# A change to a kernel

A Trainium2 kernel in Tile. Each change is traced through the code before it is run; then its result is given, and at the end why.

## The inputs

From the reference program:

~~~python
D_MODEL = 2048
BATCH = 1
SEQ = 256
DEPTH = 2
MIX_WIDTH = D_MODEL
HY_WIDTH = MIX_WIDTH // 2
HY_ORDER = 2
HY_DIRS = 2
HY_EMB = 33
HY_BANDS = (HY_EMB - 1) // 2
HY_FFN = 64
HY_RATE_MIN = 3.07
HY_RATE_MAX = 15.35
SHORT_CONV = 3
GLA_WIDTH = MIX_WIDTH - HY_WIDTH
GLA_HEADS = 4
GLA_DK = GLA_WIDTH // (2 * GLA_HEADS)
GLA_DV = GLA_WIDTH // GLA_HEADS
GLA_RANK = 16
GLA_TAU = 16.0
GLA_CHUNK = 64
RW_HEAD = 64
RW_HEADS = D_MODEL // RW_HEAD
RW_DECAY_LORA = 96
RW_ICLR_LORA = 96
RW_GATE_LORA = 256
RW_LOG_DECAY_MAX = 0.606531
RW_GN_EPS = 64e-5
D_FF = 4 * D_MODEL
NORM_EPS = 1e-6
N_EVEN = (DEPTH + 1) // 2
N_ODD = DEPTH // 2
PROJ_SPLITS = (3 * HY_WIDTH, GLA_HEADS * GLA_DK, GLA_HEADS * GLA_DK, GLA_WIDTH, GLA_WIDTH, GLA_RANK, GLA_RANK)
IN_WIDTH = sum(PROJ_SPLITS)
kernel_name = 'hybrid_hyena_gla_rwkv7_encoder'
_first_inputs = setup_inputs
~~~

The reference program's inputs, by name, type and shape:

~~~text
x: float32 [1, 256, 2048]
c: float32 [1, 2048]
mix_norm_g: float32 [1, 2048]
mix_ada_w: float32 [1, 2048, 6144]
mix_ada_b: float32 [1, 6144]
ab_w_in: float32 [1, 2048, 6176]
ab_w_out: float32 [1, 2048, 2048]
hy_conv_w: float32 [1, 3, 3072]
hy_conv_b: float32 [1, 3072]
hy_ffn_w1: float32 [1, 33, 64]
hy_ffn_b1: float32 [1, 64]
hy_freq1: float32 [1, 64]
hy_ffn_w2: float32 [1, 64, 64]
hy_ffn_b2: float32 [1, 64]
hy_freq2: float32 [1, 64]
hy_ffn_w3: float32 [1, 64, 4096]
hy_decay: float32 [1, 4096]
hy_skip: float32 [1, 2, 1024]
gla_up: float32 [1, 2, 16, 512]
gla_up_b: float32 [1, 2, 512]
gla_norm_g: float32 [1, 1024]
tm_norm_g: float32 [1, 2048]
tm_ada_w: float32 [1, 2048, 6144]
tm_ada_b: float32 [1, 6144]
rw_mu: float32 [1, 6, 2048]
rw_w_r: float32 [1, 2048, 2048]
rw_w_k: float32 [1, 2048, 2048]
rw_w_v: float32 [1, 2048, 2048]
rw_w0: float32 [1, 2, 2048]
rw_w1: float32 [1, 2, 2048, 96]
rw_w2: float32 [1, 2, 96, 2048]
rw_a0: float32 [1, 2, 2048]
rw_a1: float32 [1, 2, 2048, 96]
rw_a2: float32 [1, 2, 96, 2048]
rw_g1: float32 [1, 2048, 256]
rw_g2: float32 [1, 256, 2048]
rw_k_k: float32 [1, 2048]
rw_k_a: float32 [1, 2048]
rw_r_k: float32 [1, 32, 64]
rw_gn_g: float32 [1, 2048]
rw_gn_b: float32 [1, 2048]
rw_w_o: float32 [1, 2048, 2048]
ffn_norm_g: float32 [2, 2048]
ffn_ada_w: float32 [2, 2048, 6144]
ffn_ada_b: float32 [2, 6144]
ffn_w1: float32 [2, 2048, 8192]
ffn_w2: float32 [2, 8192, 2048]
final_norm_g: float32 [2048]
~~~

## The kernel

This version passes the check below. Parts that the changes do not touch are left out, as marked.

~~~python
# ... lines 1 to 5 stand in the diff
F32 = mybir.dt.float32
F32R = mybir.dt.float32r
AF = mybir.ActivationFunctionType
ALU = mybir.AluOpType
AX = mybir.AxisListType
PSUM = bass.MemoryType.PSUM
P = 128
T = 256
D = 2048
KT = D // P
NB = 512
KG = 4
FF = 8192
EPS = 1e-6
SUBS = ("mix", "f0", "tm", "f1")
# ... lines 21 to 27 stand in the diff
def _cols(v):
    return np.asarray(v).reshape(-1, P).T
class _Pack:
    def __init__(self):
        self.parts, self.at, self.n = [], {}, 0
    def add(self, name, a):
        full = np.zeros((P, a.shape[1]), np.float32)
        full[: a.shape[0]] = a
        self.parts.append(full)
        self.at[name] = (self.n, a.shape[1])
# ... lines 38 to 40 left out
def _hyena_constants():
# ... lines 42 to 47 left out
    kim = f[:, T : T + P].copy()
    kre = f[:, :P].copy()
# ... lines 50 to 54 left out
    tiles = lambda a: np.concatenate(np.split(a, a.shape[0] // P, axis=0), axis=1).astype(np.float32)
# ... lines 56 to 63 left out
    same = (i[:, None] // c) == (i[None, :] // c)
# ... lines 65 to 75 left out
def _rwkv_constants():
    o = {}
    for d in range(2):
        st = _block_tri(64, True, d == 1)
# ... lines 80 to 92 left out
def layout(i):
    a = {}
    a["x"] = np.asarray(i["x"])[0]
    rows = lambda w: np.asarray(w).T.reshape(3 * KT, P, 2, D // 2)
# ... lines 97 to 175 left out
    a["fg"] = np.asarray(i["final_norm_g"]).reshape(1, D)
    a = {k: np.ascontiguousarray(v, dtype=v.dtype) for k, v in a.items()}
    return a, {**pk.at, "hc": hk.at, "rc": rk.at, "rc1": rk1.at}
class Build:
    def __init__(self, ctx, tc, A, out, at, stages=None, dbg=None):
        self.ctx, self.tc, self.nc, self.A, self.out, self.at = ctx, tc, tc.nc, A, out, at
        self.stages = stages or SUBS + ("final",)
        self.dbg = dbg or {}
        self.n = 0
        self.label = "io"
    def name(self, s="t"):
        self.n += 1
        return f"{self.label}_{s}_{self.n}"
    def t(self, pool, shape, tag, bufs=None, dt=F32):
        return pool.tile(list(shape), dt, name=self.name(tag), tag=tag, bufs=bufs)
    def pool(self, ctx, name, bufs=1, **kw):
        return ctx.enter_context(self.tc.tile_pool(name=name, bufs=bufs, **kw))
    def dump(self, key, ap):
        if key in self.dbg:
            self.nc.sync.dma_start(self.dbg[key], ap)
    def run(self):
        nc, ctx, A = self.nc, self.ctx, self.A
        self.const = self.pool(ctx, "const")
        self.wp = self.pool(ctx, "wp", bufs=3)
# ... lines 200 to 205 stand in the diff
        self.ps = self.pool(ctx, "ps", bufs=4, space=PSUM)
        npv = A["pv"].shape[1]
        self.pv = self.t(self.const, [P, npv], "pv")
        nc.sync.dma_start(self.pv, A["pv"])
        self.xstack = ctx.enter_context(ExitStack())
        self.ones = self.t(self.const, [P, P], "ones")
        nc.vector.memset(self.ones, 1.0)
        self.ident = self.v("ident")
        self.s = self.t(self.const, [P, D], "s")
        nc.sync.dma_start(self.s, A["c"].partition_broadcast(P))
        for b in range(4):
            u, sb = self.t(self.tmp, [P, NB], "u"), self.s[:, b * NB : (b + 1) * NB]
            nc.scalar.activation(u, sb, AF.Tanh, scale=0.5)
            nc.vector.tensor_scalar(u, u, 0.5, 0.5, ALU.mult, ALU.add)
            nc.vector.tensor_tensor(sb, sb, u, ALU.mult)
        self.ada_left = {(s, i): KT for s in self.stages if s in SUBS for i in range(3)}
        self.ada_next, self.ada_sum, self.ada_out, self.ada_done = [], {}, {}, {}
        self.label = self.stages[0]
        if self.stages[0] != "mix":
            self.load_x()
        for s in SUBS:
            if s in self.stages:
                self.label = s
                self.rate = RATE[s]
                if s[0] == "f":
                    self.ffn(s)
                elif s == "mix":
                    self.mix()
                else:
                    self.rwkv()
        self.final()
    def load_x(self):
        self.open_x(self.A["x"].rearrange("(j p) d -> p j d", p=P))
        self.ssq = self.t(self.small, [P, 2, 4], "ssq")
# ... lines 240 to 251 stand in the diff
    def ada_load(self):
        left, s = self.ada_left, self.label
        todo = [(s, 2)] if not left.get((s, 0)) and not left.get((s, 1)) else []
        if s == "mix" and left.get((s, 0)) != left.get((s, 1)):
            todo = [(s, 1)]
        todo += [(q, i) for q in SUBS for i in range(2)]
        for u in todo:
            if left.get(u):
                w = self.t(self.wp, [P, 2, D // 2], "w")
                i = KT - left[u]
                self.nc.sync.dma_start(w, self.A["ada_" + u[0]][u[1] * KT + i])
                left[u] -= 1
                return [*u, i, w, 0]
    def bg(self, n=1):
        for _ in range(n):
            while len(self.ada_next) < 2:
                u = self.ada_load()
                if u is None:
                    break
                self.ada_next.append(u)
# ... lines 272 to 279 left out
    def bg_gen(self, n):
        for _ in range(n):
            if self.bg():
                yield 1
    def need(self, s, third, i=KT - 1):
        while self.ada_done.get((s, third), -1) < i:
            assert self.bg()
        return self.ada_out[(s, third)]
    def ada_half(self, s, third, i, w, j):
        nc, V = self.nc, self.nc.vector
        u = (s, third)
        if i == 0 and j == 0:
            self.ada_sum[u] = self.t(self.small, [P, 2, KT], "as", bufs=4)
            self.ada_out[u] = self.t(self.small, [P, KT], f"ss{third}")
        a, r = self.ada_sum[u], self.ada_out[u]
        V.scalar_tensor_tensor(w[:, j], w[:, j], 1.0, self.s[:, j * (D // 2) : (j + 1) * (D // 2)], ALU.mult, ALU.mult, accum_out=a[:, j, i : i + 1])
        group = 2 if s == "mix" and third < 2 else 4
        if j == 0 or (i + 1) % group:
            return
        c = slice(i + 1 - group, i + 1)
        V.tensor_tensor(r[:, c], a[:, 0, c], a[:, 1, c], ALU.add)
        V.tensor_tensor(r[:, c], r[:, c], self.v(f"ab_{s}")[:, third * KT :][:, c], ALU.add)
# ... lines 302 to 316 stand in the diff
    def rstd(self, total, n, eps, shape):
        nc = self.nc
        v = self.t(self.small, shape, "rv")
        nc.vector.tensor_scalar(v, total, 1.0 / n, eps, ALU.mult, ALU.add)
# ... lines 321 to 329 left out
    def row_rstd(self):
        nc = self.nc
        tot = self.t(self.small, [P, 2], "tot")
        nc.vector.tensor_reduce(tot, self.ssq, AX.X, ALU.add)
        return self.rstd(tot, D, EPS, [P, 2])
    def norm_t(self, s, split=True):
        h, step = self.norm_steps(s, split)
        for k2 in range(KT // 2):
            step(k2)
        return (lambda k: [a[:, k % 8, :] for a in h[k // 8]]) if split else h
    def norm_steps(self, s, split=True):
        nc = self.nc
        r = self.row_rstd()
        dg = self.t(self.small, [P, 2, P], "dg", bufs=1)
        for j in range(2):
            nc.vector.tensor_scalar(dg[:, j, :], self.ident, r[:, j : j + 1], None, ALU.mult)
        if split:
            h = [[self.t(self.hp, [P, KT // 2, T], "h", dt=F32R) for _ in range(2)] for _ in range(2)]
# ... lines 348 to 373 left out
    def split(self, a, hi, lo, eng=None):
        self.nc.scalar.copy(hi, a)
        (eng or self.nc.vector).tensor_tensor(lo, a, hi, ALU.subtract)
    def parts(self, w, nj=2):
        n = w.shape[1]
        for i in range(0, n, n // 2):
            a = w[:, i : i + n // 2]
            wh, wl = [self.t(self.ws, [P, n // 2, w.shape[2]], t, dt=F32R) for t in ("wh", "wl")]
# ... lines 382 to 384 left out
    def load(self, name, n, g, pools):
        p = pools[self.n % len(pools)]
        w = self.t(p, [P, KG, NB], "w")
        self.nc.sync.dma_start(w, self.A[name][n, g])
        self.due += self.rate
        while self.due >= 1.0:
            self.due -= 1.0
            self.bg()
        return w
    def prod(self, out, l, r, start, stop):
        mm = self.nc.tensor.matmul
        mm(out, lhsT=l[0], rhs=r[0], start=start, stop=False)
        mm(out, lhsT=l[0], rhs=r[1], start=False, stop=False)
        mm(out, lhsT=l[1], rhs=r[0], start=False, stop=stop)
    def feat_tiles(self, pt, k0, w, act):
        for j, wh, wl in w:
            k = k0 + j
            for q in range(4):
                c = slice(q * P, (q + 1) * P)
                self.prod(pt[q // 2][:, q % 2, :], (wh[:, c], wl[:, c]), act(k), k == 0 and q % 2 == 0, k == KT - 1 and q % 2 == 1)
    def feat_block(self, name, n, act, pools):
        pt = [self.t(self.mm, [P, 2, T], "mm") for _ in range(2)]
        for g in range(KT // KG):
            self.feat_tiles(pt, g * KG, self.parts(self.load(name, n, g, pools)), act)
        return pt
    def tok_block(self, name, n, ks, act, pools, pt=None):
        pt = pt or [self.t(self.mm, [P, NB], "mm") for _ in range(2)]
        for g in range(ks[0] // KG, ks[1] // KG):
            w = self.load(name, n, g, pools)
            for j, wh, wl in self.parts(w):
                k = g * KG + j
                hi, lo = act(k)
                for m in range(2):
                    c = slice(m * P, (m + 1) * P)
                    self.prod(pt[m], (hi[:, c], lo[:, c]), (wh, wl), k == ks[0], k == ks[1] - 1)
# ... lines 420 to 432 stand in the diff
    def hc(self, name):
        o, n = self.at["hc"][name]
        return self.hcv[:, o : o + n]
    def sine(self, ps, b, f):
        nc = self.nc
        pool = self.tmp
        y = self.t(pool, [64, T], "u")
        nc.vector.tensor_scalar(y, ps, self.hc(b)[:64], self.hc(f)[:64], ALU.add, ALU.mult)
# ... lines 441 to 452 left out
    def filters(self, bp, spec):
        nc, A = self.nc, self.A
        ps = self.t(self.ps, [64, T], "ps")
        nc.tensor.matmul(ps, lhsT=self.hc("hy_w1")[:33], rhs=self.hc("zT")[:33], start=True, stop=True)
        f = self.sine(ps, "hy_ffn_b1", "hy_freq1")
        ps = self.t(self.ps, [64, T], "ps")
        nc.tensor.matmul(ps, lhsT=self.hc("hy_w2")[:64], rhs=f, start=True, stop=True)
        f = self.sine(ps, "hy_ffn_b2", "hy_freq2")
        F, Fi, Fa = self.hc("F"), self.hc("Fim0"), self.hc("Fa0")
        yield 1
        for o in range(2):
            fil = []
            for d in range(2):
# ... lines 466 to 472 left out
                for tt in range(2):
                    q = self.t(bp, [P, 1024], "b")
                    nc.scalar.activation(q, dk, AF.Exp, scale=self.hc("nt")[:, tt : tt + 1])
                    for b in range(2):
                        sl = slice(b * NB, (b + 1) * NB)
# ... lines 478 to 495 left out
            for b in range(2):
                sl = slice(b * NB, (b + 1) * NB)
# ... lines 498 to 510 left out
    def spectral(self, bp, src, k, cb):
        nc = self.nc
        F = self.hc("F")
        sl = slice(cb * NB, (cb + 1) * NB)
# ... lines 515 to 533 left out
    def short_conv(self, bp, pt, n):
        nc = self.nc
        u = self.t(bp, [P, 4, T], "b")
        for q in range(4):
            c = n * 4 + q
            w = [self.v(f"cw{j}")[:, c : c + 1] for j in range(3)]
            src = pt[q // 2][:, q % 2, :]
# ... lines 541 to 557 left out
    def hyena(self, bp, yp, spec, lhs, cb, first):
# ... lines 559 to 561 left out
        k0 = self.spectrum(spec, 0)
# ... lines 563 to 581 left out
    def gla(self, bp, yp, lhs):
        nc, A = self.nc, self.A
# ... lines 584 to 589 left out
        for k, wh, wl in self.parts(wlr):
# ... lines 591 to 645 left out
        for tt in range(2):
            aa = [att[:, tt, :], self.t(self.tmp, [P, NB], "u")]
            for d in range(2):
                pt = self.t(self.ps, [P, H, P], "ps")
                for h in range(H):
                    sl = slice(tt * P, (tt + 1) * P)
# ... lines 652 to 654 left out
        S = {}
        for step in range(3):
            for d in range(2):
                c = step if d == 0 else 3 - step
                nxt = c + 1 if d == 0 else c - 1
                rows = slice((c % 2) * 64, (c % 2) * 64 + 64)
# ... lines 661 to 679 left out
        for tt in range(2):
# ... lines 681 to 700 left out
            for h in range(H):
                sl = slice(h * T, (h + 1) * T)
# ... lines 703 to 713 left out
    def mix(self):
        nc = self.nc
        with ExitStack() as st:
            self.lp = self.pool(st, "lp")
            bp = self.pool(st, "bp", bufs=13, reuse_waits="tile")
# ... lines 719 to 730 left out
            for k2 in range(KT // 2):
                ws = {}
# ... lines 733 to 747 left out
            yp = self.pool(st, "yp", bufs=4, reuse_waits="tile")
            y = [self.hyena(bp, yp, spec, lhs, cb, first) for cb in range(2)]
            y += self.gla(bp, yp, lhs)
            yh = [[self.t(self.hp, [P, KT // 2, T], "h", dt=F32R) for _ in range(2)] for _ in range(2)]
            for i in range(4):
                if "y" in self.dbg:
                    nc.sync.dma_start(self.dbg["y"][:, 4 * i : 4 * i + 4, :], y[i])
                for q in range(0, 4, 2):
                    c = slice(i % 2 * 4 + q, i % 2 * 4 + q + 2)
                    self.split(y[i][:, q : q + 2, :], *(a[:, c, :] for a in yh[i // 2]))
            yl = lambda k: [a[:, k % 8, :] for a in yh[k // 8]]
        self.open_x(self.A["x"].rearrange("(j p) d -> p j d", p=P))
        for n in range(4):
            pt = self.tok_block("w_out", n, (0, KT), yl, [self.wp])
            self.residual("mix", n, pt)
# ... lines 763 to 767 left out
    def pt(self, shape):
        if self.npt is not None:
            self.npt += 1
        return self.t(self.ps, shape, "ps") if self.npt is None or self.npt % 2 else self.t(self.mm, shape, "mm")
    def weave(self, *streams):
        live = [[0.0, *g] if len(g) == 3 else [0.0, *g, 0] for g in streams if g[0] is not None]
        while live:
            s = min(live, key=lambda s: (s[0] + 0.5) / s[2])
            s[0] += 1
            if s[3]:
                with self.tc.high_priority(s[3]):
                    done = next(s[1], None) is None
            else:
# ... lines 781 to 786 stand in the diff
                yield 1
    def inv_sqrt(self, v, pool, tag, bufs=None):
        nc = self.nc
        r, q = (self.t(pool, list(v.shape), tag, bufs=bufs) for _ in range(2))
        nc.scalar.activation(r, v, AF.Ln)
        nc.scalar.activation(r, r, AF.Exp, scale=-0.5)
        nc.vector.scalar_tensor_tensor(q, r, -0.5, r, ALU.mult, ALU.mult)
        nc.vector.tensor_tensor(q, q, v, ALU.mult)
# ... lines 795 to 803 stand in the diff
        def ahead(i):
# ... lines 805 to 815 stand in the diff
        for i in range(tiles // 2):
            x, v = nxt
            if 2 * i + 2 < tiles:
                nxt = ahead(i + 1)
            for k in range(2):
                yield 2 * i + k, [a[:, k, :] for a in x], [a[:, k, :] for a in v]
    def rwkv_linear(self, name, n, j, out):
        steps = self.stream(name, n, self.xd[j], KT)
        yield next(steps)
        pt = [self.t(self.mm, [P, 2, T], "mm") for _ in range(2)]
# ... lines 826 to 832 stand in the diff
            self.nc.scalar.copy(out[:, 2 * q : 2 * q + 2, :], pt[q])
        yield 1
    def in_turn(self, gens, lead):
        for i, g in enumerate(gens):
            n = 18 if i == 0 else 17
            for j in range(n):
                if j == n - lead and i + 1 < len(gens):
                    next(gens[i + 1])
# ... lines 841 to 857 stand in the diff
        self.ab = [tc.dram_tile([P, 2304], F32, name=f"ab{p}") for p in range(16)]
# ... lines 859 to 865 stand in the diff
            self.pc = self.t(kp, [P, 16, 2, 4], "pc")
            self.ksc = self.t(kp, [P, 2, KT], "ksc")
            nc.vector.tensor_scalar(self.ksc[:, 0, :], self.v("ka"), 0.5, None, ALU.mult)
            nc.vector.tensor_scalar(self.ksc[:, 1, :], self.v("ka"), -0.5, 1.0, ALU.mult, ALU.add)
            vp = self.pool(st, "vp", reuse_waits="tile")
            vt = {}
            def values(n, pool):
                def tiles():
                    vt[n] = self.t(pool, [P, 4, T], "v")
# ... lines 875 to 881 stand in the diff
                self.rcv[n] = self.t(pool, [P, A[n].shape[1]], n)
                nc.scalar.dma_start(self.rcv[n], A[n])
            self.hw = self.t(rk, [97, 2, T], "hw")
            self.ha = self.t(rk, [97, 2, T], "ha")
            kr = {}
            def keys(n):
                k, r = (self.t(rk, [P, 4, T], t, bufs=2) for t in ("k", "r"))
                kr[n] = [r, k]
                yield from self.rwkv_linear("rw_k", n, 2, lambda: k)
                kr[n] += self.norm_keys(rk, n, k)
            mains = [g for n in range(4) for g in (keys(n), self.rwkv_linear("rw_r", n, 0, lambda n=n: kr[n][0]))]
            mains = self.in_turn(mains + [values(0, vp)], LD)
            with ExitStack() as st2:
                self.hp = self.pool(st2, "hp", bufs=4, reuse_waits="tile")
                h, norm = self.norm_steps("tm", False)
                xx = [self.t(self.hp, [P, 8, T], "h") for _ in range(2)]
# ... lines 898 to 904 left out
                nc.scalar.dma_start(xs, self.x)
                self.xstack.close()
                self.rate = 0.0
                mixes = self.spill_mixes(h, xx)
# ... lines 909 to 915 stand in the diff
                    r, k, kk, kh = kr[n]
                    up = [None, None]
                    def lane(o):
                        for i in range(2):
                            p = 4 * n + 2 * i + o
                            if o == 0:
                                up[i] = self.t(p1, [97, 4, T], "up", bufs=2)
                                nc.sync.dma_start(up[i], A["rw_up"][p // 2])
                            c = p % 4
                            yield from self.rwkv_keys(p1, p, r[:, c, :], k[:, c, :], kk[:, c, :], kh[:, c, :], up[i][:, :, o * P : (o + 1) * P])
                    def late():
                        for _ in range(3):
                            yield 1
# ... lines 929 to 995 stand in the diff
                u = self.t(self.tmp, [P, 2, T], "u")
                for q in range(2):
                    self.mixed(h, xx, j, k + q, u[:, q, :])
                self.nc.sync.dma_start(self.xd[j][:, k : k + 2, :], u)
                yield 1
    def lora(self, h, xx):
        nc, A = self.nc, self.A
        acc = [self.t(self.ps, [P, 2, T], "ps") for _ in range(3)]
        for k in range(KT):
            if k % 2 == 0:
                w = self.t(self.wp, [P, 2, 640], "w")
                nc.sync.dma_start(w, A["rw_lo"][k // 2])
            for n, j in enumerate((1, 4, 5)):
                m = 96 if n < 2 else P
                z = self.t(self.tmp, [P, T], "u")
                self.mixed(h, xx, j, k, z)
                for d in range(2):
                    c0 = n * 192 + d * m
                    nc.tensor.matmul(acc[n][:m, d, :], lhsT=w[:, k % 2, c0 : c0 + m], rhs=z, start=k == 0 and d == 0, stop=k == KT - 1 and d == 1)
# ... lines 1015 to 1019 left out
        nc.scalar.copy(ha[:96], acc[1][:96])
        nc.scalar.activation(hg, acc[2], AF.Tanh, scale=0.5)
        nc.gpsimd.tensor_scalar(hg, hg, 0.5, 0.5, ALU.mult, ALU.add)
    def norm_keys(self, rp, n, k):
        nc = self.nc
        V = nc.vector
        col = lambda i: self.v("kk")[:, 4 * n + i : 4 * n + i + 1]
        ss = self.t(rp, [P, 4, T], "kk", bufs=2)
# ... lines 1028 to 1040 left out
    def rwkv_keys(self, rp, p, r, k, kk, kh, up):
        nc, A = self.nc, self.A
        V, Gp, S, PE = nc.vector, nc.gpsimd, nc.scalar, nc.tensor
# ... lines 1044 to 1050 left out
        for d in range(2):
# ... lines 1052 to 1087 left out
            pts = []
# ... lines 1089 to 1104 left out
        pt = self.pt([P, T])
        PE.matmul(pt, lhsT=self.rc("bo"), rhs=kr, start=True, stop=True)
# ... lines 1107 to 1110 left out
    def invert(self, b):
        nc, V = self.nc, self.nc.vector
        nd = self.nd[b]
        e = self.t(self.ep, [P, 32, 32], "E")
        for d in range(2):
            for quad in range(4):
                src = bass.AP(tensor=nd.tensor, offset=nd.offset + 32 * quad * 2048 + 1024 * d + 32 * (quad % 2), ap=[[64, 16], [2048, 32], [1, 32]])
# ... lines 1118 to 1130 left out
        for d in range(2):
            ps = slice(64 * d, 64 * d + 64)
# ... lines 1133 to 1136 left out
    def pair_load(self, rp, p):
# ... lines 1138 to 1150 left out
        for quad in range(4):
            rows, h = slice(32 * quad, 32 * quad + 32), quad % 2
# ... lines 1153 to 1157 left out
    def pair_prep(self, rp, z, v):
        nc = self.nc
        V, Gp, S, PE = nc.vector, nc.gpsimd, nc.scalar, nc.tensor
        halves = (slice(0, 64), slice(64, 128))
        c4 = lambda ap: ap.rearrange("p (c t) -> p c t", t=64)
        X, Tt, N = z["X"], z["T"], z["N"]
        z["v"] = v
        z["S"], z["Q"], z["BKT"], z["M"] = ([None] * 4, [None] * 4), [], [], []
        vp = self.pt([P, 4, P])
# ... lines 1167 to 1170 left out
        for d in range(2):
            Q = self.t(rp, [P, 4, 2, 64], "Q", bufs=6)
# ... lines 1173 to 1200 left out
        for d in range(2):
# ... lines 1202 to 1208 left out
            for cc in range(2):
                r1 = slice(64 * cc, 64 * cc + 32)
                V.tensor_scalar(y[r1], pt[r1], -1.0, None, ALU.mult)
            yield 1
            pt = self.pt([P, 4, 32])
            for n in range(4):
                for cc in range(2):
                    r1, r2 = slice(64 * cc, 64 * cc + 32), slice(64 * cc + 32, 64 * cc + 64)
                    if d == 0:
                        PE.matmul(pt[r1, n, :], lhsT=Tt[r1, n, :], rhs=y[r1, n, :], start=True, stop=True, tile_position=(64 * cc, 64 * cc))
                    else:
                        PE.matmul(pt[r2, n, :], lhsT=y[r1, n, :], rhs=X[r1, 4 + n, :32], start=True, stop=True, tile_position=(64 * cc, 64 * cc + 32))
            for cc in range(2):
                rr = slice(64 * cc + 32 * d, 64 * cc + 32 * d + 32)
                S.copy(X[rr, 4 * d : 4 * d + 4, 32 * (1 - d) : 32 * (1 - d) + 32], pt[rr])
            yield 1
    def pair_chain(self, rp, z):
        nc = self.nc
        V, Gp, S, PE = nc.vector, nc.gpsimd, nc.scalar, nc.tensor
        halves = (slice(0, 64), slice(64, 128))
        X, p = z["X"], z["p"]
        z["r"] = self.t(rp, [P, 2, T], "r", bufs=2)
        nc.sync.dma_start(z["r"], self.ab[p][:, :2048].rearrange("p (d n) -> p d n", d=2)[:, :, T : 2 * T])
        z["bon"] = self.t(rp, [P, T], "bon", bufs=4)
        nc.sync.dma_start(z["bon"], self.ab[p][:, 2048:])
        z["g2"] = self.t(rp, [P, 2, P], "g2", bufs=3)
        nc.sync.dma_start(z["g2"], self.A["rw_g2"][p // 4][:, :, p % 4 * P : p % 4 * P + P])
        st = [None, None]
        for step in range(4):
            cs = (step, 3 - step)
            r0 = []
            for d, c in enumerate(cs):
# ... lines 1241 to 1258 stand in the diff
            for d, c in enumerate(cs):
                Q, pc = z["Q"][d], self.pc[:, p, d, :]
# ... lines 1261 to 1267 stand in the diff
                else:
                    V.scalar_tensor_tensor(new, pt, pc[:, c : c + 1], st[d], ALU.mult, ALU.add)
                S.copy(Q[:64, nx, 0, :], new[:64])
                V.tensor_copy(Q[64:, nx, 1, :], new[64:])
                z["S"][d][nx] = new
# ... lines 1273 to 1278 stand in the diff
            pt = self.pt([P, T])
            for step in range(4):
                c = step if d == 0 else 3 - step
                cs = slice(c * 64, c * 64 + 64)
                for hd in range(2):
                    hs = halves[hd]
                    if step:
                        PE.matmul(pt[hs, cs], lhsT=z["S"][d][c][hs, :], rhs=z["r"][hs, d, cs], start=True, stop=False)
                    PE.matmul(pt[hs, cs], lhsT=z["Q"][d][:, c, hd, :], rhs=z["M"][d][:, hd, c, 64:], start=step == 0, stop=True)
            if d == 0:
                S.copy(o, pt)
            else:
                V.tensor_tensor(o, o, pt, ALU.add)
            yield 1
    def pair_tail(self, rp, z, yd):
        nc = self.nc
        V, Gp, S, PE = nc.vector, nc.gpsimd, nc.scalar, nc.tensor
        p, o, bon = z["p"], z["o"], z["bon"]
        col = lambda n: self.v(n)[:, p : p + 1]
        pt = self.pt([P, T])
        PE.matmul(pt, lhsT=self.rc("bo"), rhs=o, start=True, stop=True)
        Gp.tensor_tensor(bon, bon, z["v"], ALU.mult)
        yield 1
        V.scalar_tensor_tensor(o, pt, -1.0 / 64.0, o, ALU.mult, ALU.add)
        sq = self.t(rp, [P, T], "gn", bufs=4)
        S.activation(sq, o, AF.Square)
        yield 1
        pt = self.pt([P, T])
        PE.matmul(pt, lhsT=self.rc("bo"), rhs=sq, start=True, stop=True)
        yield 1
        va = self.t(rp, [P, T], "gn", bufs=4)
        V.tensor_scalar(va, pt, 1.0 / 64.0, 64e-5, ALU.mult, ALU.add)
        rs, q = self.inv_sqrt(va, rp, "gn", 4)
        yield 1
        V.scalar_tensor_tensor(rs, q, 1.5, rs, ALU.add, ALU.mult)
        V.tensor_tensor(o, o, rs, ALU.mult)
        S.activation(o, o, AF.Identity, scale=col("rw_gn_g"), bias=col("rw_gn_b"))
        yield 1
        Gp.tensor_tensor(o, o, bon, ALU.add)
        pt = self.pt([P, T])
        for j in range(2):
# ... lines 1320 to 1326 stand in the diff
        with ExitStack() as st:
            hid_p = self.pool(st, "hid", bufs=8, reuse_waits="tile")
            wx = self.pool(st, "wx", bufs=2, reuse_waits="tile")
            pools = [self.wp, wx]
            h = self.norm_t(s)
            for half in range(2):
                hid = []
                for n in range(8):
                    if n % 2 == 0:
                        hid.append([self.t(hid_p, [P, 8, T], "hid", dt=F32R) for _ in range(2)])
                    pt = self.feat_block(f"w1_{l}", 8 * half + n, h, pools)
                    for q in range(2):
                        u = self.t(self.tmp, [P, 2, T], "u")
                        nc.scalar.activation(u, pt[q], AF.Relu)
                        nc.vector.tensor_tensor(u, u, u, ALU.mult)
                        c = slice((n % 2) * 4 + 2 * q, (n % 2) * 4 + 2 * q + 2)
                        self.split(u, *(a[:, c, :] for a in hid[-1]), nc.gpsimd)
                act = lambda k: [a[:, k % 8, :] for a in hid[k // 8 - 4 * half]]
                for n in range(D // NB):
                    pt = self.tok_block(f"w2_{l}", n, (32 * half, 32 * half + 32), act, pools)
                    self.residual(s, n, pt, half == 1)
    def final(self):
        self.label = "fin"
        nc = self.nc
        if "final" not in self.stages:
# ... lines 1352 to 1358 stand in the diff
            for b in range(4):
                sl = slice(b * NB, (b + 1) * NB)
                nc.vector.scalar_tensor_tensor(self.x[:, j, sl], self.x[:, j, sl], r[:, j : j + 1], fg[:, sl], ALU.mult, ALU.mult)
            nc.sync.dma_start(ov[:, j, :], self.x[:, j, :])
def kernel(**inputs):
    import concourse.bacc as bacc
    import concourse.tile as tile
    from concourse.bass_utils import run_bass_kernel_spmd
    arrays, at = layout(inputs)
    nc = bacc.Bacc("TRN2", target_bir_lowering=False, num_devices=1)
    A = {n: nc.dram_tensor(f"in_{n}", a.shape, mybir.dt.from_np(a.dtype), kind="ExternalInput").ap() for n, a in arrays.items()}
    out = nc.dram_tensor("out", (T, D), F32, kind="ExternalOutput").ap()
    with tile.TileContext(nc) as tc, ExitStack() as ctx:
        Build(ctx, tc, A, out, at).run()
    r = run_bass_kernel_spmd(nc, [{f"in_{n}": a for n, a in arrays.items()}], core_ids=[0])
    return r.results[0]["out"].reshape(1, T, D)
~~~

## The check

Each version is built for the chip and then run in the instruction-level simulator with its race detector on. The run must end, and the outputs must be finite and agree with the reference within bounds. A version can fail by a data race, a semaphore race, a deadlock, NaN or inf, wrong values, a read of memory that it has not written, or a refusal by the build. The simulator fills memory that was never written with NaN and refuses most reads of bytes that still belong to an earlier tile. Tile gives a tile its slot at its first write; tiles of one tag take their slots in the order in which the code first writes them, while other ready work may be reordered; a deadlock over slots is found when the kernel is built.

## Change 1, to the kernel above

~~~diff
--- before.py
+++ after.py
@@ -1,5 +1,5 @@
 import math
-from contextlib import ExitStack
+from contextlib import ExitStack, nullcontext
 import numpy as np
 import concourse.bass as bass
 from concourse import mybir
@@ -21,7 +21,10 @@
 FX, FN, NU, XD = 4, 2, 1, 4
 RATE = {"mix": 1.8, "f0": 1.3, "tm": 0.8, "f1": 0.8}
 HA, HB, HN, HT = 1000, 1000, 0, 0
-BG, IV, CH, MT, B0, M0, M1, WO, LD = 3, 12, 7, 6, 2, 4, 4, 15, 4
+LG, MK, XS = 2, 7, 4
+W1, W2, X1, X2 = 2, 2, 1, 1
+BG, IV, CH, MT, B0, B1, M0, M1, LD = 4, 12, 7, 5, 2, 14, 4, 4, 4
+PK = 8
 def _weight_blocks(w):
     k, n = w.shape
     return w.reshape(k // (KG * P), KG, P, n // NB, NB).transpose(3, 0, 2, 1, 4)
@@ -200,6 +203,8 @@
         self.due, self.rate = 0.0, 0.0
         self.small = self.pool(ctx, "small", bufs=2)
         self.tmp = self.pool(ctx, "tmp", bufs=4)
+        self.gstack = ctx.enter_context(ExitStack())
+        self.open_gate()
         self.wstack = ctx.enter_context(ExitStack())
         self.open_work()
         self.mm = self.pool(ctx, "mm", bufs=4, space=PSUM)
@@ -240,12 +245,14 @@
         for j in range(2):
             for b in range(4):
                 self.square_sum(j, b)
+    def open_gate(self):
+        self.gp = self.pool(self.gstack, self.name("gp"), reuse_waits="tile")
     def open_work(self):
         self.hp = self.pool(self.wstack, self.name("hp"), bufs=4, reuse_waits="tile")
         self.ws = self.pool(self.wstack, self.name("ws"), bufs=3, reuse_waits="tile")
-    def open_x(self, src):
+    def open_x(self, src, eng=None):
         self.x = self.t(self.pool(self.xstack, self.name("xp"), side="right", reuse_waits="tile"), [P, 2, D], "x")
-        self.nc.scalar.dma_start(self.x, src)
+        (eng or self.nc.scalar).dma_start(self.x, src)
     def v(self, name):
         o, n = self.at[name]
         return self.pv[:, o : o + n]
@@ -302,15 +309,19 @@
         if third == 1:
             V.scalar_tensor_tensor(r[:, c], r[:, c], 1.0, self.v(f"g_{s}")[:, c], ALU.add, ALU.mult)
         elif third == 2:
-            if i + 1 == group:
-                self.gate = self.t(self.const, [P, D], "gate")
-            dg = self.t(self.tmp, [P, 4, P], "u")
-            pt = self.t(self.ps, [P, 4, P], "ps")
-            for q in range(4):
-                V.tensor_scalar(dg[:, q], self.ident, r[:, i - 3 + q : i - 2 + q], None, ALU.mult)
-                nc.tensor.matmul(pt[:, q], lhsT=self.ones, rhs=dg[:, q], start=True, stop=True)
-            nc.scalar.copy(self.gate[:, (i - 3) * P : (i + 1) * P], pt)
+            if i + 1 == group and s != "tm":
+                self.gate = self.t(self.gp, [P, D], "gate")
+            if s != "tm":
+                self.spread(r, i // 4, self.gate[:, (i - 3) * P : (i + 1) * P])
         self.ada_done[u] = i
+    def spread(self, r, n, out):
+        nc = self.nc
+        dg = self.t(self.tmp, [P, 4, P], "u")
+        pt = self.t(self.ps, [P, 4, P], "ps")
+        for q in range(4):
+            nc.vector.tensor_scalar(dg[:, q], self.ident, r[:, 4 * n + q : 4 * n + q + 1], None, ALU.mult)
+            nc.tensor.matmul(pt[:, q], lhsT=self.ones, rhs=dg[:, q], start=True, stop=True)
+        nc.scalar.copy(out, pt.rearrange("p q t -> p (q t)"))
     def square_sum(self, j, b):
         junk = self.t(self.tmp, [P, NB], "u")
         self.nc.scalar.activation(junk, self.x[:, j, b * NB : (b + 1) * NB], AF.Square, accum_out=self.ssq[:, j, b : b + 1])
@@ -420,13 +431,17 @@
         return pt
     def residual(self, s, n, pt, last=True):
         nc = self.nc
-        self.need(s, 2)
+        r = self.need(s, 2)
         sl = slice(n * NB, (n + 1) * NB)
+        if s == "tm":
+            gate = self.gates[n // 2][:, 2 * (n % 2) : 2 * (n % 2) + 2, :].rearrange("p a t -> p (a t)")
+        else:
+            gate = self.gate[:, sl]
         if n == 0 and last:
             self.ssq = self.t(self.small, [P, 2, 4], "ssq")
         for m in range(2):
             u = self.t(self.tmp, [P, NB], "u")
-            nc.vector.tensor_tensor(u, pt[m], self.gate[:, sl], ALU.mult)
+            nc.vector.tensor_tensor(u, pt[m], gate, ALU.mult)
             nc.vector.tensor_tensor(self.x[:, m, sl], self.x[:, m, sl], u, ALU.add)
             if last:
                 self.square_sum(m, n)
@@ -781,6 +796,8 @@
                 done = next(s[1], None) is None
             if done:
                 live.remove(s)
+    def paced(self):
+        return self.tc.issue_after(self.marks[-LG]) if LG and len(self.marks) >= LG else nullcontext()
     def take(self, gen, n):
         for _ in range(n):
             if gen is not None and next(gen, None) is not None:
@@ -795,9 +812,15 @@
         return r, q
     def mixed(self, h, xx, j, k, o):
         self.nc.vector.scalar_tensor_tensor(o, xx[k // 8][:, k % 8, :], self.v(f"mu{j}")[:, k : k + 1], h[k // 8][:, k % 8, :], ALU.mult, ALU.add)
-    def open_linear(self, st, bufs):
+    def open_linear(self, st, bufs, fine, finex):
+        self.fine, self.finex = fine, finex
         self.ws = self.pool(st, self.name("ws"), bufs=bufs, reuse_waits="tile")
         self.xt = self.pool(st, self.name("xt"), bufs=bufs, reuse_waits="tile")
+    def split_weights(self, w, v):
+        m = 2 * NB // self.fine
+        flat = lambda a, j: a.rearrange("p k n -> p (k n)")[:, j * m : (j + 1) * m]
+        for j in range(self.fine):
+            self.split(flat(w, j), *(flat(a, j) for a in v))
     def stream(self, name, n, src, tiles):
         nc = self.nc
         w = [self.load(name, n, 0, [self.wp])]
@@ -805,11 +828,13 @@
             u = self.t(self.xt, [P, 2, T], "xu", bufs=2)
             nc.sync.dma_start(u, src[:, 2 * i : 2 * i + 2, :])
             x = [self.t(self.xt, [P, 2, T], t, dt=F32R) for t in ("xh", "xl")]
-            self.split(u, *x, nc.gpsimd)
+            for j in range(self.finex):
+                c = slice(j * T // self.finex, (j + 1) * T // self.finex)
+                self.split(u[:, :, c], *(a[:, :, c] for a in x), nc.gpsimd)
             if i % 2 == 1 and 2 * i + 2 < tiles:
                 w.append(self.load(name, n, i // 2 + 1, [self.wp]))
             v = [self.t(self.ws, [P, 2, NB], t, dt=F32R) for t in ("wh", "wl")]
-            self.split(w[i // 2][:, 2 * (i % 2) : 2 * (i % 2) + 2], *v)
+            self.split_weights(w[i // 2][:, 2 * (i % 2) : 2 * (i % 2) + 2], v)
             return x, v
         nxt = ahead(0)
         yield 1
@@ -826,7 +851,8 @@
         for k, x, w in steps:
             for q in range(4):
                 c = slice(q * P, (q + 1) * P)
-                self.prod(pt[q // 2][:, q % 2, :], [a[:, c] for a in w], x, k == 0 and q % 2 == 0, k == KT - 1 and q % 2 == 1)
+                with self.paced() if q == 0 else nullcontext():
+                    self.prod(pt[q // 2][:, q % 2, :], [a[:, c] for a in w], x, k == 0 and q % 2 == 0, k == KT - 1 and q % 2 == 1)
             yield 1
         out = out()
         for q in range(2):
@@ -841,17 +867,58 @@
                 next(g)
                 yield 1
             next(g, None)
-    def rwkv_out(self, yd, n, pt, tiles):
-        steps = self.stream("rw_o", n, yd, tiles)
-        yield next(steps)
-        pt += [self.t(self.mm, [P, NB], "mm") for _ in range(2)]
-        for k, y, w in steps:
-            for m in range(2):
-                self.prod(pt[m], [a[:, m * P : (m + 1) * P] for a in y], w, k == 0, False)
-            yield 1
+    def rwkv_out(self, yd, ns, k0, k1, pts, pool):
+        nc = self.nc
+        self.npt = None
+        for n in ns:
+            if n not in pts:
+                pts[n] = [self.t(pool, [P, NB], "mm" if pool is self.mm else "ps") for _ in range(2)]
+                if k0:
+                    for m in range(2):
+                        u = self.t(self.tmp, [P, NB], "u")
+                        nc.sync.dma_start(u, self.part[2 * (n - 2) + m])
+                        nc.tensor.matmul(pts[n][m], lhsT=self.ident, rhs=u, start=True, stop=False)
+        units = [(i, n) for i in range(k0 // 2, k1 // 2) for n in ns]
+        w, x = [], {}
+        def load(u):
+            a = self.t(self.wp, [P, 2, 2, NB], "w")
+            for s, (i, n) in enumerate(units[2 * u : 2 * u + 2]):
+                nc.sync.dma_start(a[:, s], self.A["rw_o"][n, i // 2][:, i % 2 * 2 : i % 2 * 2 + 2])
+            w.append(a)
+        def ahead(u):
+            i, n = units[u]
+            if i not in x:
+                x.clear()
+                x[i] = [self.t(self.xt, [P, 2, T], t, dt=F32R) for t in ("xh", "xl")]
+                y = self.t(self.xt, [P, 2, T], "xu", bufs=2)
+                nc.sync.dma_start(y, yd[:, 2 * i : 2 * i + 2, :])
+                self.split(y, *x[i], nc.gpsimd)
+            if u % 2 == 1 and u + 1 < len(units):
+                load(u // 2 + 1)
+            v = [self.t(self.ws, [P, 2, NB], t, dt=F32R) for t in ("wh", "wl")]
+            self.split_weights(w[u // 2][:, u % 2], v)
+            return x[i], v
+        def ready(u):
+            return u == len(units) or self.tails >= min(2 * units[u][0] + 2, 14)
+        load(0)
+        while not ready(0):
+            yield 1
+        nxt = ahead(0)
+        for u, (i, n) in enumerate(units):
+            y, v = nxt
+            while not ready(u + 1):
+                yield 1
+            if u + 1 < len(units):
+                nxt = ahead(u + 1)
+            for k in range(2):
+                for m in range(2):
+                    with self.paced() if m == 0 else nullcontext():
+                        self.prod(pts[n][m], [a[:, k, m * P : (m + 1) * P] for a in y], [a[:, k, :] for a in v], i + k == 0, 2 * i + k == PK - 1 and k1 == PK)
+                yield 1
     def rwkv(self):
         nc, A, tc = self.nc, self.A, self.tc
         self.wstack.close()
+        self.gstack.close()
         xs = tc.dram_tile([P, 2, D], F32, name="x_spill")
         self.xd = {j: tc.dram_tile([P, KT, T], F32, name=f"mix{j}") for j in (0, 2, 3)}
         yd = tc.dram_tile([P, KT, T], F32, name="y_spill")
@@ -859,7 +926,7 @@
         self.nd = [tc.dram_tile([P, 2, 1024], F32, name=f"nd{b}") for b in range(4)]
         self.rx = [tc.dram_tile([4, 32, 1024], F32, name=f"rx{b}") for b in range(4)]
         self.rt = [tc.dram_tile([4, 32, 1024], F32, name=f"rt{b}") for b in range(4)]
-        self.npt = 0
+        self.npt, self.marks, self.tails = 0, [], 0
         with ExitStack() as st:
             kp = self.pool(st, "kp", reuse_waits="tile")
             self.hg = self.t(kp, [P, 2, T], "hg")
@@ -875,7 +942,7 @@
                     return vt[n]
                 yield from self.rwkv_linear("rw_v", n, 3, tiles)
             st1 = st.enter_context(ExitStack())
-            self.open_linear(st1, 3)
+            self.open_linear(st1, 3, W1, X1)
             rk = self.pool(st1, "rk", reuse_waits="tile")
             self.rcv = {}
             for n, pool in (("rc", kp), ("rc1", rk)):
@@ -909,7 +976,8 @@
                 for _ in range(8):
                     next(mixes)
                 self.weave((self.lora(h, xx), 16), (mixes, 16), (self.take(mains, 35), 35))
-            self.ep = self.pool(st, "ep", side="right", reuse_waits="tile")
+            se = st.enter_context(ExitStack())
+            self.ep = self.pool(se, "ep", side="right", reuse_waits="tile")
             with st1:
                 p1 = self.pool(st1, "p1", reuse_waits="tile")
                 for n in range(4):
@@ -929,67 +997,81 @@
                         yield from lane(1)
                     self.weave((self.take(mains, 34), 34 if n < 3 else 17), (lane(0), 21), (late(), 24), (self.invert(n - 1) if n else None, 34))
             with ExitStack() as st1:
-                self.open_linear(st1, 2)
+                self.open_linear(st1, 2, W2, X2)
                 p2 = self.pool(st1, "p2", reuse_waits="tile")
                 tc.keep_in_program_order(nc.scalar.preload_act_table_set("natural_log_exp_and_others"))
                 inv = self.invert(3)
                 Z = [self.pair_load(p2, p) for p in range(2)]
-                main = values(1, p2)
+                pts = {}
+                self.part = tc.dram_tile([4, P, NB], F32, name="part")
+                def work():
+                    for n in range(1, 4):
+                        yield from values(n, (vp, p2)[n % 2])
+                    if PK:
+                        yield from self.rwkv_out(yd, (2, 3), 0, PK, pts, self.mm)
+                        for n in (2, 3):
+                            for m in range(2):
+                                u = self.t(self.tmp, [P, NB], "u")
+                                nc.scalar.copy(u, pts[n][m])
+                                nc.sync.dma_start(self.part[2 * (n - 2) + m], u)
+                            del pts[n]
+                    yield from self.rwkv_out(yd, (0, 1), 0, 14, pts, self.mm)
+                    yield from self.rwkv_out(yd, (2,), PK, 14, pts, self.ps)
+                def spread_gate(pool):
+                    r, g = self.need("tm", 2), self.t(pool, [P, 4, T], "v")
+                    for i in range(2):
+                        self.spread(r, 2 * len(self.gates) + i, g[:, 2 * i : 2 * i + 2, :].rearrange("p a t -> p (a t)"))
+                    self.gates.append(g)
+                main = work()
                 for _ in self.take(main, M0):
                     pass
                 self.weave((self.pair_prep(p2, Z[0], vt[0][:, 0, :]), 12), (self.take(main, M1), M1))
-                chains, pt0, pt1 = {}, [], []
+                chains, self.gates = {}, []
                 for p in range(18):
-                    if p in (3, 7):
-                        main = values(p // 4 + 2, (vp, p2)[p // 4 % 2])
-                        next(main)
-                    if p == WO - 1:
-                        main = self.rwkv_out(yd, 0, pt0, 14)
-                        next(main)
                     if p < 16:
                         chains[p] = self.pair_chain(p2, Z[p])
                     nx = None
                     if p < 15:
                         nx = self.pair_prep(p2, Z[p + 1], vt[(p + 1) // 4][:, (p + 1) % 4, :])
+                    if p == 17:
+                        self.npt = None
+                        spread_gate(vp)
                     if p < 14:
                         Z.append(self.pair_load(p2, p + 2))
-                    if p == 17:
-                        self.npt = None
-                        other = self.rwkv_out(yd, 1, pt1, 14)
+                    mt = MT[p] if isinstance(MT, tuple) else MT
                     self.weave(
-                        (other, 15) if p == 17 else (None, 1),
                         (chains[p - 1], 6, HB) if 0 < p < 17 else (None, 1),
                         (self.take(chains[p], CH), CH, HA) if p < 16 else (None, 1),
                         (nx, 12, HN),
                         (self.pair_tail(p2, Z[p - 2], yd) if p > 1 else None, 8, HT),
-                        (self.take(main, MT), MT) if main is not None and p not in (3, 7, WO - 1) else (None, 1),
-                        (self.take(inv, IV), IV) if p * IV < 34 else (self.bg_gen(BG), BG) if p >= B0 else (None, 1),
+                        (self.take(main, mt) if p < 17 else main, mt),
+                        (self.take(inv, IV), IV) if p * IV < 34 else (self.bg_gen(BG), BG) if B0 <= p <= B1 else (None, 1),
                     )
+                    if p == 33 // IV:
+                        se.close()
+                    if p == XS:
+                        self.open_x(xs, nc.sync)
+                spread_gate(p2)
+                run = lambda *a: [None for _ in self.rwkv_out(yd, *a)]
+                run((3,), PK, 14, pts, self.ps)
+                self.last = [Z[14 + i]["o"] for i in range(2)]
                 y = [self.t(self.xt, [P, 2, T], t, dt=F32R) for t in ("xh", "xl")]
-                for i in range(2):
-                    self.split(Z[14 + i]["o"], *(a[:, i, :] for a in y))
-                for n, pt in enumerate((pt0, pt1)):
-                    w = self.load("rw_o", n, 3, [self.wp])
+                for q, o in enumerate(self.last):
+                    self.split(o, *(a[:, q, :] for a in y))
+                w = None
+                for n in range(4):
+                    if n % 2 == 0:
+                        w = self.t(self.wp, [P, 2, 2, NB], "w")
+                        for i in range(2):
+                            nc.sync.dma_start(w[:, i], self.A["rw_o"][n + i, 3][:, 2:])
                     v = [self.t(self.ws, [P, 2, NB], t, dt=F32R) for t in ("wh", "wl")]
-                    self.split(w[:, 2:], *v)
-                    for i in range(2):
+                    self.split_weights(w[:, n % 2], v)
+                    for k in range(2):
                         for m in range(2):
-                            self.prod(pt[m], [a[:, i, m * P : (m + 1) * P] for a in y], [a[:, i, :] for a in v], False, i == 1)
+                            self.prod(pts[n][m], [a[:, k, m * P : (m + 1) * P] for a in y], [a[:, k, :] for a in v], False, k == 1)
+                    self.residual("tm", n, pts[n])
+        self.open_gate()
         self.open_work()
-        yh = [[self.t(self.hp, [P, 8, T], "h", dt=F32R) for _ in range(2)] for _ in range(2)]
-        for k in range(0, KT, 2):
-            u = self.t(self.tmp, [P, 2, T], "u")
-            nc.sync.dma_start(u, yd[:, k : k + 2, :])
-            self.split(u, *(a[:, k % 8 : k % 8 + 2, :] for a in yh[k // 8]))
-        if "y" in self.dbg:
-            nc.sync.dma_start(self.dbg["y"], yd)
-        self.open_x(xs)
-        for n, pt in enumerate((pt0, pt1)):
-            self.residual("tm", n, pt)
-        yl = lambda k: [a[:, k % 8, :] for a in yh[k // 8]]
-        for n, pool in ((2, self.ps), (3, self.mm)):
-            pt = [self.t(pool, [P, NB], "ps" if n == 2 else "mm") for _ in range(2)]
-            self.residual("tm", n, self.tok_block("rw_o", n, (0, KT), yl, [self.wp], pt))
     def spill_mixes(self, h, xx):
         for j in (2, 0, 3):
             for k in range(0, KT, 2):
@@ -1241,18 +1323,22 @@
                 rows = halves[c % 2]
                 pt = self.pt([P, 2, 64])
                 for hd in range(2):
-                    PE.matmul(pt[rows, hd, :], lhsT=z["M"][d][:, hd, c, :64], rhs=z["Q"][d][:, c, hd, :], start=True, stop=True)
+                    mark = PE.matmul(pt[rows, hd, :], lhsT=z["M"][d][:, hd, c, :64], rhs=z["Q"][d][:, c, hd, :], start=True, stop=True)
                 R0 = self.t(rp, [P, 2, 64], "R0", bufs=6)
                 (S.copy if d == 0 else V.tensor_copy)(R0[rows], pt[rows])
                 r0.append(R0)
+            if MK & 1:
+                self.marks.append(mark.ins)
             yield 1
             for d, c in enumerate(cs):
                 rows, Q = halves[c % 2], z["Q"][d]
                 pt = self.pt([P, 64])
                 for hd in range(2):
-                    PE.matmul(pt[halves[hd], :], lhsT=X[rows, 4 * d + 2 * hd + c // 2, :], rhs=r0[d][rows, hd, :], start=True, stop=True)
+                    mark = PE.matmul(pt[halves[hd], :], lhsT=X[rows, 4 * d + 2 * hd + c // 2, :], rhs=r0[d][rows, hd, :], start=True, stop=True)
                 V.tensor_scalar(Q[:64, c, 0, :], pt[:64], -1.0, None, ALU.mult)
                 S.activation(Q[64:, c, 1, :], pt[64:], AF.Copy, scale=-1.0)
+            if MK & 2:
+                self.marks.append(mark.ins)
             yield 1
             if step == 3:
                 break
@@ -1261,7 +1347,7 @@
                 nx = c + 1 if d == 0 else c - 1
                 pt = self.pt([P, 64])
                 for hd in range(2):
-                    PE.matmul(pt[halves[hd], :], lhsT=z["BKT"][d][:, c, halves[hd]], rhs=Q[:, c, hd, :], start=True, stop=True)
+                    mark = PE.matmul(pt[halves[hd], :], lhsT=z["BKT"][d][:, c, halves[hd]], rhs=Q[:, c, hd, :], start=True, stop=True)
                 new = self.t(rp, [P, 64], "S", bufs=12)
                 if step == 0:
                     V.tensor_scalar(new, pt, pc[:, c : c + 1], None, ALU.mult)
@@ -1273,6 +1359,8 @@
                 if step < 2:
                     st[d] = self.t(rp, [P, 64], "SP", bufs=4)
                     Gp.tensor_scalar(st[d], new, pc[:, nx : nx + 1], None, ALU.mult)
+            if MK & 4:
+                self.marks.append(mark.ins)
             yield 1
         z["o"] = o = self.t(rp, [P, T], "o", bufs=3)
         for d in range(2):
@@ -1320,7 +1408,9 @@
             PE.matmul(pt, lhsT=z["g2"][:, j, :], rhs=self.hg[:, j, :], start=j == 0, stop=j == 1)
         yield 1
         V.tensor_tensor(o, o, pt, ALU.mult)
-        nc.sync.dma_start(yd[:, p, :], o)
+        if p < 14:
+            nc.sync.dma_start(yd[:, p, :], o)
+        self.tails += 1
     def ffn(self, s):
         nc = self.nc
         l = int(s[1])
@@ -1352,7 +1442,7 @@
             nc.sync.dma_start(self.out.rearrange("(j p) d -> p j d", p=P), self.x)
             return
         r = self.row_rstd()
-        fg = self.t(self.const, [P, D], "gate")
+        fg = self.t(self.gp, [P, D], "gate")
         nc.scalar.dma_start(fg, self.A["fg"].partition_broadcast(P) if hasattr(self.A["fg"], "partition_broadcast") else self.A["fg"].to_broadcast([P, D]))
         ov = self.out.rearrange("(j p) d -> p j d", p=P)
         for j in range(2):
~~~

### Trace

1. Hunks, in order.
- `nullcontext` import; constants `LG, MK, XS, W1, W2, X1, X2, B1, PK` added, `WO` gone, MT now 5, BG 4.
- `open_gate`: a left-side pool `gp` opened below `hp`/`ws`; `open_x` gains an engine.
- `ada_half` third 2: the gate goes to `gp`, and "tm" defers its gate; `spread` uses one "u" and one "ps" tile.
- `residual`: "tm" takes its gate from `self.gates`.
- `paced`: NoSync edges to chain marks.
- `open_linear`, `split_weights`, `stream`: splits in pieces.
- `rwkv_out` rewritten: units (i, n), "mm" or "ps" accumulators, DRAM `part`.
- `rwkv`: `gstack` closed, `ep` in `se`, `work()`, a new weave, `x` reopened at p == 4, the tail of the projection inside the pool.
- `pair_chain` marks; `pair_tail` counts `tails` and skips the `yd` write for p ≥ 14; `final` takes `fg` from `gp`.

2. Gate lifetime. Is `gp` ever used while closed? `wstack.close()` then `gstack.close()` is last-in-first-out. During "tm", `ada_load` offers `(s, 2)` only for the current label, and `s != "tm"` skips both the tile and the spread. f1's third comes after `self.open_gate()`. `fg` is `[P, D]`, the same tag and size. Closed.

3. `split_weights` with fine = 2: m = 512, pieces 0:512 and 512:1024 of a flat 1024, covering `[P, 2, NB]`. With finex = 1, c = 0:256. Every byte of wh/wl/xh/xl is written before the matmuls. GpSimd subtracts SBUF only.

4. `work()` timing. One `rwkv_linear` yields 1 + 16 + 1 = 18. Steps taken are M0 + M1 = 8, then 5 per p. `vt[1]` is looked up at p = 3, after 23 steps (18 needed); `vt[2]` at p = 7, after 43 (36 needed); `vt[3]` at p = 11, after 63 (54 needed). No missing key.

5. Can `vt[2]` overwrite `vt[0]` in `vp` before its last reader? Its copy is step 36, the third main step of p = 5, at weave fraction 0.5. The last read, `Gp.tensor_tensor(bon, bon, z["v"], ...)` for pair 3, is in the first tail step of p = 5, at 0.0625. `vt[3]` over `vt[1]`: step 54, the first main step of p = 9, at 0.1, after pair 7's tail at 0.0625. Tile also releases a slot only after all its accessors. The gate tiles reuse tag "v" at p = 17 (`vp`; pair 11's tail was at p = 13) and after the loop (`p2`; pair 15's tail was at p = 17). No conflict.

6. `rwkv_out(yd, (2, 3), 0, 8, ..., self.mm)` starts at step 55, p = 9. Units: i = 0..3 for n = 2 and 3, so 8. Rows 2i and 2i+1 of `yd` need tails ≥ 2i + 2; pair 7's tail ends in p = 9, giving 8. `ready` is tested before `ahead`, so the DMA read is traced after the write and Tile orders it. Weights: `rw_o[n, i // 2][:, i % 2 * 2 : +2]`; i = 3 gives group 1, tiles 2:4, which is k = 6, 7. Start is at i + k == 0; stop is at 2*3 + 1 == 7. Correct.

7. Step 71 copies four "mm" tiles through "u" into `part[0..3]`, then (0, 1) starts in the same tag. i = 6 needs 14 tails, reached when pair 13's tail ends in p = 15. Then p = 16 runs u = 11, 12, 13 and begins (2,). At p = 17 `main` runs to exhaustion, so `pts[2]` exists. Units i = 4, 5, 6: `load(0)` fills both halves, `load(1)` fills only half 0, and u = 2 reads half 0. No unwritten read.

8. Accumulation after the spill: `nc.tensor.matmul(pts[n][m], lhsT=self.ident, rhs=u, start=True, ...)` puts the partial through the PE and clears the bits over the bank, which is the safe way to seed that the Trainium skill's PSUM page gives. Later products have `i + k == 0` false, and k = 14, 15 end with stop. Sums are k 0..7 + 8..13 + 14..15 = 16 tiles for n = 2, 3, and 0..13 + 14..15 for n = 0, 1. Each group holds its own bank.

9. PSUM slots: can they deadlock? `self.npt = None` from p = 9 sends every later `pt` to "ps", so the four "mm" slots belong to the projection alone. Four "ps" slots serve chain, prep, tail and spread; each printed `pt` is drained without needing a later tile. In p = 17 `pts[2]` takes two, after chain 15 and tails 14 and 15 are traced. `pair_prep` ended at p = 14. After the loop both spreads have run, `pts[3]` takes the last two, and nothing then asks for "ps": `need("tm", 2)` is already met inside `residual`. Eight banks exactly, with no ninth request. Some `pair_prep` lines are left out, but they share four slots until p = 14.

10. "w" slots (3): `ada_next` can hold two. `load(u // 2 + 1)` is traced before the second half of the current weights is split. With two ada tiles held, the new DMA can wait on that split; the split needs the old weights, already loaded, and ws slots freed by earlier products, so it does not wait on the DMA. At u = 11, one weight tile plus two ada tiles can be held, and bg's next load follows the use of a popped one. No cycle.

11. `paced`: the mark is always traced earlier, on PE, so the edge points backwards. Could the mark need a slot freed by the paced product? Marks sit in chain matmuls whose `pt` slots rotate as in step 9; the projection's accumulators do not starve them. No cycle.

12. Right side: invert(3) is taken 12 steps in each of p = 0, 1, 2, which is 36 against its 34. `se.close()` follows at 33 // 12 = 2, then `open_x(xs, nc.sync)` at p = 4. `xs` was filled by the scalar DMA before `xstack.close()`, and Tile tracks it. `x` takes 16 KiB beside `p2`, against the freed 8 KiB gate and `ep`. The total cannot be formed, since the left-out lines hold `p2` tiles.

13. Last block: `Z[14]`, `Z[15]` "o" are still live, since the splits after the loop read them, and their tag of 3, whose last writers are pairs 13, 14, 15, has room for both. `rw_o[n + i, 3][:, 2:]` is k = 14, 15. The gate for n is `gates[n // 2]`, half n % 2, 512 columns, matching `spread(r, 2*len + i)`. `ssq` is created at n = 0 and filled by all four n for f1. The skipped `yd` rows 14, 15 have no reader left, since the units stop at i = 6.

14. Forecast. No fault was found. The riskiest access is the partial sum's return from `part` into "ps" while tails still run; it is closed by the tracked DRAM tile, the start=True identity matmul and the slot count of step 9. What remains is SBUF space from the early `x`, and slot pressure in unprinted lines. A pass is expected.

Verdict before the run: it passes the check (chance of passing: 77 in 100).

### Result

The version passed the check.

## Why change 1 passed

A near version deadlocked:

~~~text
DeadlockException: Deadlock detected!
Tile tm_ps_4372_23607 (needed by I-23609, InstMatmult from kernel.py::323) is waiting for a slot of tag 'ps' of pool 'ps' (bufs=4); all of that tag's slots are held by tm_ps_4323_23408, tm_ps_4324_23409, tm_ps_4344_23493, tm_ps_4345_23494.
Tile f1_w_4473_24198 (needed by I-24199, InstDMACopy from kernel.py::269) is waiting for a slot of tag 'w' of pool 'wp' (bufs=3); all of that tag's slots are held by f1_w_4447_23947, f1_w_4457_24064, f1_w_4467_24137.
If the tiles on a line above must be live at the same time, raise bufs= for their tag or give some of them another tag.
  line 1454, in kernel: with tile.TileContext(nc) as tc, ExitStack() as ctx:
~~~

From that version to this one (the hunks that bear on the fault; 4 others are left out):

~~~diff
--- before.py
+++ after.py
@@ -435,6 +435,5 @@
         sl = slice(n * NB, (n + 1) * NB)
         if s == "tm":
-            gate = self.t(self.rp, [P, NB], "gb", bufs=GBF)
-            self.spread(r, n, gate)
+            gate = self.gates[n // 2][:, 2 * (n % 2) : 2 * (n % 2) + 2, :].rearrange("p a t -> p (a t)")
         else:
             gate = self.gate[:, sl]
@@ -1019,9 +1018,14 @@
                     yield from self.rwkv_out(yd, (0, 1), 0, 14, pts, self.mm)
                     yield from self.rwkv_out(yd, (2,), PK, 14, pts, self.ps)
+                def spread_gate(pool):
+                    r, g = self.need("tm", 2), self.t(pool, [P, 4, T], "v")
+                    for i in range(2):
+                        self.spread(r, 2 * len(self.gates) + i, g[:, 2 * i : 2 * i + 2, :].rearrange("p a t -> p (a t)"))
+                    self.gates.append(g)
                 main = work()
                 for _ in self.take(main, M0):
                     pass
                 self.weave((self.pair_prep(p2, Z[0], vt[0][:, 0, :]), 12), (self.take(main, M1), M1))
-                chains, self.rp = {}, p2
+                chains, self.gates = {}, []
                 for p in range(18):
                     if p < 16:
@@ -1030,4 +1034,7 @@
                     if p < 15:
                         nx = self.pair_prep(p2, Z[p + 1], vt[(p + 1) // 4][:, (p + 1) % 4, :])
+                    if p == 17:
+                        self.npt = None
+                        spread_gate(vp)
                     if p < 14:
                         Z.append(self.pair_load(p2, p + 2))
@@ -1045,8 +1052,8 @@
                     if p == XS:
                         self.open_x(xs, nc.sync)
-                self.last = [Z[14 + i]["o"] for i in range(2)]
-                self.marks = []
+                spread_gate(p2)
                 run = lambda *a: [None for _ in self.rwkv_out(yd, *a)]
                 run((3,), PK, 14, pts, self.ps)
+                self.last = [Z[14 + i]["o"] for i in range(2)]
                 y = [self.t(self.xt, [P, 2, T], t, dt=F32R) for t in ("xh", "xl")]
                 for q, o in enumerate(self.last):
~~~

The easiest place to break was the "ps" tag. It has `bufs=4`, and both `pts[2]` and `pts[3]` come from `self.ps`, two tiles each, live until their `residual`.

The near version built each gate inside `residual`, with `self.spread(r, n, gate)`, and `spread` opens `pt = self.t(self.ps, [P, 4, P], "ps")`. At `residual("tm", 0, ...)` all four slots were taken. The message says so: tile tm_ps_4372_23607, needed by a matmul, waits while tm_ps_4323_23408, tm_ps_4324_23409, tm_ps_4344_23493 and tm_ps_4345_23494 hold the tag. They are likely `pts[2]` and `pts[3]`. Those are freed only by the residuals of n = 2 and 3, which come later and need spreads of their own: a cycle. The line on tag 'w' is likely a consequence, since the f1 loads queue behind the blocked work.

The passing version calls `spread_gate(vp)` at `p == 17`, before `pts[2]` takes two slots, and `spread_gate(p2)` before `run((3,), PK, 14, pts, self.ps)` takes the last two. `residual` then only reads `self.gates[n // 2]` and asks for no PSUM.

The rule, from the message: a tile needs a free slot of its tag. Tile found the cycle while building, so the near version gives no program.

The trace in hindsight. The forecast was right. Step 9 decided it: "both spreads have run, `pts[3]` takes the last two, and nothing then asks for "ps"".

Step 7 is false in "`p = 16` runs u = 11, 12, 13 and begins (2,)". Pair 13's tail ends on its seventh call in p = 15, at 6.5/8 = 0.8125, before the fifth main step at 0.9. So u = 11 does not wait; but each unit takes two main steps, one `yield` per k, so p = 16 runs u = 9, 10 and the first half of u = 11, and p = 17 runs the rest of u = 11, u = 12, 13 and all three units of (2,). `pts[2]` takes its slots in p = 17, and step 9 stands.

Step 9 rested partly on unprinted `pair_prep` lines, step 10 on the unprinted lines of `bg`, and step 12 formed no space total. The pass settles these doubts for the build and the simulator; a chip run is not run.

To carry over. When accumulators are moved into a PSUM tag that helpers also use, list which tiles hold its slots at each later request, and check that no request falls while all are held by tiles whose release depends on it.
